# A change to a kernel

A Trainium2 kernel in Tile. Each change is traced through the code before it is run; then its result is given, and at the end why.

## The inputs

From the reference program:

~~~python
D_MODEL = 2048
BATCH = 1
SEQ = 256
DEPTH = 1
ATT_HEAD_DIM = 64
ATT_Q_HEADS = 16
ATT_KV_HEADS = 4
ATT_GROUP = ATT_Q_HEADS // ATT_KV_HEADS
WINDOW = 128
ATT_BLOCK = WINDOW
ATT_WIDTH = ATT_Q_HEADS * ATT_HEAD_DIM
KV_WIDTH = ATT_KV_HEADS * ATT_HEAD_DIM
POOL_WINDOWS = (2, 4, 8, 16)
POOL_GROUPS = len(POOL_WINDOWS)
POOL_WIDTH = D_MODEL // 2
POOL_GROUP_DIM = POOL_WIDTH // POOL_GROUPS
D_INNER = D_MODEL
SSM_HEAD_DIM = 64
SSM_HEADS = D_INNER // SSM_HEAD_DIM
SSM_GROUPS = 4
HEADS_PER_GROUP = SSM_HEADS // SSM_GROUPS
D_STATE = 128
CONV_K = 4
CHUNK = 128
CONV_CH = D_INNER + 2 * SSM_GROUPS * D_STATE
N_BRANCH = 3
D_FF = -(-8 * D_MODEL // (3 * 256)) * 256
EPS = 1e-6
IN_WIDTHS = (ATT_WIDTH, KV_WIDTH, KV_WIDTH, POOL_WIDTH, D_INNER, CONV_CH, SSM_HEADS, N_BRANCH * D_MODEL)
IN_COLS = sum(IN_WIDTHS)
kernel_name = 'hybrid_gated_swa_pool_ssd_block'
_drawn_inputs = setup_inputs
def setup_inputs(seed: int = 0) -> dict:
    key = jax.random.key(seed)
    ks = jax.random.split(key, 24)
    f32 = jnp.float32
    def nrm(k, shape, scale):
        return jax.random.normal(k, shape, f32) * scale
    dt0 = jnp.exp(jax.random.uniform(ks[6], (DEPTH, SSM_HEADS), f32, np.log(1e-3), np.log(1e-1)))
    dt_bias = dt0 + jnp.log(-jnp.expm1(-dt0))
    a_log = jnp.log(jax.random.uniform(ks[7], (DEPTH, SSM_HEADS), f32, 1.0, 16.0))
    return {
        'x': nrm(ks[0], (BATCH, SEQ, D_MODEL), 1.0),
        'ln1_w': 1.0 + nrm(ks[1], (DEPTH, D_MODEL), 0.05),
        'w_in': nrm(ks[2], (DEPTH, D_MODEL, IN_COLS), D_MODEL ** -0.5),
        'attn_sink': nrm(ks[3], (DEPTH, ATT_Q_HEADS), 0.5),
        'conv_w': nrm(ks[4], (DEPTH, CONV_K, CONV_CH), CONV_K ** -0.5),
        'conv_b': nrm(ks[5], (DEPTH, CONV_CH), 0.02),
        'dt_bias': dt_bias,
        'a_log': a_log,
        'd_skip': 1.0 + nrm(ks[8], (DEPTH, SSM_HEADS), 0.1),
        'ssm_norm_w': 1.0 + nrm(ks[9], (DEPTH, D_INNER), 0.05),
        'pool_w': nrm(ks[10], (DEPTH, POOL_GROUPS, POOL_GROUP_DIM, POOL_GROUP_DIM), POOL_GROUP_DIM ** -0.5),
        'pool_scale': 1.0 + nrm(ks[11], (DEPTH, POOL_WIDTH), 0.1),
        'w_attn_br': nrm(ks[12], (DEPTH, ATT_WIDTH, D_MODEL), ATT_WIDTH ** -0.5),
        'w_pool_br': nrm(ks[13], (DEPTH, POOL_WIDTH, D_MODEL), POOL_WIDTH ** -0.5),
        'w_ssm_br': nrm(ks[14], (DEPTH, D_INNER, D_MODEL), D_INNER ** -0.5),
        'w_out': nrm(ks[15], (DEPTH, D_MODEL, D_MODEL), D_MODEL ** -0.5),
        'ln2_w': 1.0 + nrm(ks[16], (DEPTH, D_MODEL), 0.05),
        'w_gate_up': nrm(ks[17], (DEPTH, D_MODEL, 2 * D_FF), D_MODEL ** -0.5),
        'w_down': nrm(ks[18], (DEPTH, D_FF, D_MODEL), D_FF ** -0.5),
        'final_w': 1.0 + nrm(ks[19], (D_MODEL,), 0.05),
    }
def setup_inputs(seed=0):
    import zlib
    import numpy as np
    out = dict(_drawn_inputs(seed))
    spreads = {}
    factors = {'attn_sink': 8.0, 'conv_b': 4.188}
    for name, (base, spread) in spreads.items():
        noise = np.random.default_rng([zlib.crc32(name.encode()), seed]).standard_normal(out[name].shape)
        drawn = base * np.exp(spread * noise) if base else spread * noise
        out[name] = __import__('jax').numpy.asarray(drawn.astype(out[name].dtype))
    for name, factor in factors.items():
        out[name] = (out[name] * factor).astype(out[name].dtype)
    return out
~~~

## The kernel

This version passes the check below. Parts that the changes do not touch are left out, as marked.

~~~python
from collections import deque
from contextlib import ExitStack
import numpy as np
import concourse.bass as bass
import concourse.tile as tile
from concourse import mybir
from concourse._compat import with_exitstack
F32 = mybir.dt.float32
F32R = mybir.dt.float32r
AF = mybir.ActivationFunctionType
ALU = mybir.AluOpType
AX = mybir.AxisListType
P = 128
D = 2048
SEQ = 256
T = SEQ // P
EPS = 1e-6
KD = D // P
HD = 64
KVH = 4
QG = 4
C_Q = 0
C_K = 1024
C_V = 1280
C_U = 1536
C_Z = 2560
C_XBC = 4608
C_DT = 7680
C_G = 7712
NB = 512
POOL_WINDOWS = (2, 4, 8, 16)
PADW = 16
SSM_HEADS = 32
GROUPS = 4
HPG = 8
DFF = 5632
FB = DFF // NB
SHARE = 1.4 / 1024
FF_PARTS = (range(0, 4), range(4, 8), range(8, FB))
NEG = -1e30
K_LE = 0
K_GT = 128
K_MC = 256
K_MP = 384
K_IV = 512
K_N = K_IV + 4 * PADW
def constants():
    c = np.zeros((P, K_N), np.float32)
    r = np.arange(P)
    c[:, K_LE:K_LE + P] = r[:, None] <= r[None, :]
    c[:, K_GT:K_GT + P] = r[:, None] > r[None, :]
    c[:, K_MC:K_MC + P] = np.where(r[None, :] > r[:, None], 0.0, NEG)
    c[:, K_MP:K_MP + P] = np.where(r[None, :] <= r[:, None], 0.0, NEG)
    for g, w in enumerate(POOL_WINDOWS):
        n = np.minimum(np.arange(PADW) + 1, w).astype(np.float32)
        c[:, K_IV + g * PADW:K_IV + (g + 1) * PADW] = np.float32(1.0) / n
    return np.concatenate([np.eye(P, dtype=np.float32), c], axis=1)
@with_exitstack
def hybrid_block(ctx: ExitStack, tc: tile.TileContext, ins, out):
    nc = tc.nc
    pe, dve, act, pool, sp = nc.tensor, nc.vector, nc.scalar, nc.gpsimd, nc.sync
    const = ctx.enter_context(tc.tile_pool(name="const", bufs=1))
    wpool = ctx.enter_context(tc.tile_pool(name="wpool", bufs=1))
    work = ctx.enter_context(tc.tile_pool(name="work", bufs=1))
    small = ctx.enter_context(tc.tile_pool(name="small", bufs=1))
    dram = ctx.enter_context(tc.tile_pool(name="dram", bufs=1, space=bass.MemoryType.DRAM))
    early_pool = ExitStack()
    early = early_pool.enter_context(tc.tile_pool(name="early", bufs=1))
    ps_acc = ctx.enter_context(tc.tile_pool(name="ps_acc", bufs=4, space=bass.MemoryType.PSUM))
    ps_tr = ctx.enter_context(tc.tile_pool(name="ps_tr", bufs=2, space=bass.MemoryType.PSUM))
    ps_sm = ctx.enter_context(tc.tile_pool(name="ps_sm", bufs=2, space=bass.MemoryType.PSUM))
    def k4(shape, dt=F32, name="k4"):
        return work.tile([P, *shape], dt, tag="k4", name=name, bufs=22)
    def k2(shape, dt=F32, name="k2", tag="k2", bufs=6):
        return work.tile([P, *shape], dt, tag=tag, name=name, bufs=bufs)
    def k1(shape, dt=F32, name="k1", tag="k1", bufs=6):
        return early.tile([P, *shape], dt, tag=tag, name=name, bufs=bufs)
    def tiny(shape, name, bufs=2):
        return small.tile([P, *shape], F32, tag=name, name=name, bufs=bufs)
    def acc():
        return ps_acc.tile([P, NB], F32, tag="acc", name="acc")
    def tr():
        return ps_tr.tile([P, NB], F32, tag="tr", name="tr")
    def sm():
        return ps_sm.tile([P, NB], F32, tag="sm", name="sm")
    def bc(ap, shape):
        while ap.ndim < len(shape):
            ap = ap.unsqueeze(ap.ndim)
        return ap.broadcast_to(shape)
    tasks = deque()
    spare = [0.0]
    def later(fn, cost=0.0):
        tasks.append((fn, cost))
    def pause(cost):
        tasks.append((lambda: None, cost))
    def side(share):
        spare[0] = min(spare[0] + share, 4.0)
        if tasks and spare[0] > 0:
            fn, cost = tasks.popleft()
            spare[0] -= cost
            fn()
    def finish_tasks():
        while tasks:
            tasks.popleft()[0]()
        spare[0] = 0.0
    def split(src, hi, lo, scale=None):
        if scale is None:
            a = act.copy(hi, src)
            b = dve.tensor_tensor(lo, src, hi.bitcast(F32), ALU.subtract)
        else:
            a = act.activation(hi, src, AF.Copy, scale=scale)
            b = dve.scalar_tensor_tensor(lo, src, scale, hi.bitcast(F32), ALU.mult, ALU.subtract)
        return a.ins, b.ins
    def weights(loads, shape, pieces=2):
        raw = wpool.tile([P, *shape], F32, tag="raw", name="raw", bufs=3)
        for to, src in loads:
            sp.dma_start(to(raw), src)
        n, cols = shape
        parts = []
        for h in range(pieces):
            a, b = h * (n // pieces), (h + 1) * (n // pieces)
            hi = wpool.tile([P, b - a, cols], F32R, tag="whi", name="whi", bufs=5)
            lo = wpool.tile([P, b - a, cols], F32R, tag="wlo", name="wlo", bufs=5)
            split(raw[:, a:b], hi, lo)
            parts.append((a, b, hi, lo))
        return parts
    def rows(w, k0, n, c0, cols):
        return w[k0 * P:(k0 + n) * P, c0:c0 + cols].rearrange("(k p) c -> p k c", p=P)
    def turned(w, k0, n, c0, cols):
        return [
            (b, w[(k0 + b) * P:(k0 + b + 4) * P, c0:c0 + cols].rearrange("(p k) c -> p k c", k=4))
            for b in range(0, n, 4)
        ]
    def turned_loads(w, k0, c0, cols):
        return lambda i, n: [
            ((lambda r, b=b: r[:, b:b + 4, :]), src) for b, src in turned(w, k0 + i, n, c0, cols)
        ]
    class Pairs:
        def __init__(self, n, name):
            self.t = [k4([2, 2, SEQ], F32R, name) for _ in range(n // 2)]
        def need(self, k):
            pass
        def both(self, k):
            return self.t[k // 2][:, k % 2].rearrange("p a s -> p (a s)")
        def hi(self, k):
            return self.t[k // 2][:, k % 2, 0, :]
        def lo(self, k):
            return self.t[k // 2][:, k % 2, 1, :]
    class Parts:
        def __init__(self, n, name):
            self.waiting = set()
            self.t = [
                (k4([4, SEQ], F32R, f"{name}_hi"), k4([4, SEQ], F32R, f"{name}_lo")) for _ in range(n // 4)
            ]
        def need(self, k):
            while k // 4 in self.waiting:
                tasks.popleft()[0]()
        def hi(self, k):
            return self.t[k // 4][0][:, k % 4, :]
        def lo(self, k):
            return self.t[k // 4][1][:, k % 4, :]
        def two(self, k):
            hi, lo = self.t[k // 4]
            return hi[:, k % 4:k % 4 + 2, :], lo[:, k % 4:k % 4 + 2, :]
    def three(o, xh, xl, yh, yl, first, last):
        pe.matmul(o, lhsT=xh, rhs=yh, start=first, stop=False)
        pe.matmul(o, lhsT=xh, rhs=yl, start=False, stop=False)
        pe.matmul(o, lhsT=xl, rhs=yh, start=False, stop=last)
    def tokens_block(a, nk, loads_of, cols, accs=None):
        accs = accs or [acc() for _ in range(T)]
        step = 8 if cols <= 256 else 4
        for i in range(0, nk, step):
            n = min(step, nk - i)
            a.need(i)
            pieces = weights(loads_of(i, n), [n, cols])
            for s, e, hi, lo in pieces:
                for t in range(T):
                    tok = slice(t * P, (t + 1) * P)
                    for j in range(e - s):
                        k = i + s + j
                        three(
                            accs[t][:, :cols], a.hi(k)[:, tok], a.lo(k)[:, tok], hi[:, j, :], lo[:, j, :],
                            k == 0, k == nk - 1,
                        )
                side((e - s) * cols * SHARE)
        return accs
    def plain_loads(w, k0, c0, cols):
        return lambda i, n: [(lambda r: r[:, :, :], rows(w, k0 + i, n, c0, cols))]
    def block_forms(a, pairs):
        out = {}
        def forms_of(p):
            y = k2([2, T, P], F32, "fy")
            for k in range(2):
                dve.tensor_tensor(
                    y[:, k].rearrange("p t s -> p (t s)"),
                    a.hi(2 * p + k).bitcast(F32), a.lo(2 * p + k).bitcast(F32), ALU.add,
                )
            f = k2([4, P], F32, "ff4")
            dve.tensor_tensor(f[:, 1], y[:, 0, 1], y[:, 1, 1], ALU.subtract)
            dve.tensor_tensor(f[:, 2], f[:, 1], y[:, 0, 0], ALU.subtract)
            dve.tensor_tensor(f[:, 0], f[:, 2], y[:, 1, 0], ALU.add)
            dve.tensor_tensor(f[:, 3], y[:, 0, 0], y[:, 0, 1], ALU.subtract)
            t = late.tile([P, 2, 4, P], F32R, tag="forms", name="forms", bufs=4)
            split(f, t[:, 0], t[:, 1])
            out[p] = t
        for p in pairs:
            later(lambda p=p: forms_of(p), 3.0)
        return out
    def block_loads(w, k, cols, moved):
        k0 = k // 4 * 4
        return [
            (
                (lambda r, j=j: r[:, 2 * j:2 * j + 2, :]),
                turned(w, k0, 4, c, NB)[0][1][:, k - k0:k - k0 + 2, :] if moved else rows(w, k, 2, c, NB),
            )
            for j, c in enumerate(cols)
        ]
    def block_weights(loads):
        raw = late.tile([P, 4, NB], F32, tag="sraw", name="sraw", bufs=1)
        for to, src in loads:
            sp.dma_start(to(raw), src)
        vu = late.tile([P, 2, NB], F32, tag="vu", name="vu", bufs=1)
        out = []
        def part(src):
            hi = wpool.tile([P, 2, NB], F32R, tag="whi", name="whi", bufs=5)
            lo = wpool.tile([P, 2, NB], F32R, tag="wlo", name="wlo", bufs=5)
            split(src, hi, lo)
            out.extend((hi[:, i], lo[:, i]) for i in range(2))
        part(raw[:, 0:2])
        dve.tensor_tensor(vu, raw[:, 0::3], raw[:, 2:3].broadcast_to([P, 2, NB]), ALU.add)
        part(vu)
        dve.tensor_tensor(raw[:, 2], vu[:, 0], raw[:, 3], ALU.add)
        dve.tensor_tensor(raw[:, 0], raw[:, 2], raw[:, 1], ALU.add)
        part(raw[:, 0::2])
        hi = late.tile([P, NB], F32R, tag="shi", name="shi", bufs=2)
        lo = late.tile([P, NB], F32R, tag="slo", name="slo", bufs=2)
        split(raw[:, 3], hi, lo)
        out.append((hi, lo))
        return out
    def two_blocks(a, forms, w, k0, cols, nk, moved=True):
        if forms is None:
            q2, q4, q3, q8 = tr(), tr(), sm(), sm()
            seven, s1, u2, u3, s5 = [], None, None, None, None
        else:
            q1, q7, q5, q6 = tr(), tr(), sm(), sm()
            q2, q4, q3, q8 = acc(), acc(), acc(), acc()
            seven = [0, 1]
        plain = list(range(len(seven), nk // 2))
        share = len(plain) // max(len(seven), 1)
        order = [] if seven else plain
        for i, p in enumerate(seven):
            order += [p] + plain[i * share:(i + 1) * share]
        for p in order:
            ka, kb = 2 * p, 2 * p + 1
            a.need(ka)
            if p in seven:
                while p not in forms:
                    tasks.popleft()[0]()
                f = forms[p]
                b11, b21, v, u, z, w_, b22 = block_weights(block_loads(w, k0 + ka, cols, moved))
                first, last = p == seven[0], p == seven[-1]
                tok = [slice(t * P, (t + 1) * P) for t in range(T)]
                def form(i):
                    return f[:, 0, i], f[:, 1, i]
                def tile_(k, t):
                    return a.hi(k)[:, tok[t]], a.lo(k)[:, tok[t]]
                for q, x, y, ends in (
                    (q1, tile_(ka, 0), b11, True),
                    (q7, form(3), u, True),
                    (q5, form(1), v, True),
                    (q6, form(2), w_, True),
                    (q2, tile_(kb, 0), b21, False),
                    (q4, tile_(kb, 1), z, False),
                    (q3, form(0), b22, False),
                ):
                    three(q, *x, *y, first, last and ends)
                if last:
                    s1, u2, u3, s5 = (k2([NB], F32, n) for n in ("s1", "u2", "u3", "s5"))
                    act.copy(s1, q1)
                    dve.tensor_tensor(u2, q6, s1, ALU.add)
                    dve.tensor_tensor(u3, q7, u2, ALU.add)
                    dve.tensor_tensor(s5, q5, u2, ALU.subtract)
                    dve.tensor_tensor(u2, q5, u3, ALU.subtract)
            else:
                for j, (_, _, hi, lo) in enumerate(weights(block_loads(w, k0 + ka, cols, moved), [4, NB])):
                    for t in range(T):
                        q = ((q2, q4), (q3, q8))[j][t]
                        for k in range(2):
                            xh, xl = a.hi(ka + k)[:, t * P:(t + 1) * P], a.lo(ka + k)[:, t * P:(t + 1) * P]
                            three(
                                q, xh, xl, hi[:, k], lo[:, k],
                                (q is q8 or not seven) and p == plain[0] and k == 0, p == plain[-1] and k == 1,
                            )
                    side(0.9 * 1024 * SHARE)
        return ((q2, s1), (q4, u3)), ((q3, s5), (q8, u2))
    def channels_piece(accs, a, k0, hi, lo):
        for j in range(hi.shape[1]):
            k = k0 + j
            for c in range(2):
                cols = slice(c * P, (c + 1) * P)
                pe.matmul(accs[c], lhsT=hi[:, j, cols], rhs=a.both(k), start=k == 0, stop=False)
                pe.matmul(accs[c][:, :SEQ], lhsT=lo[:, j, cols], rhs=a.hi(k), start=False, stop=k == KD - 1)
    def channels_sums(accs):
        sums = []
        for a_ in accs:
            s_ = k1([SEQ], F32, "cs", "cs", 3)
            act.copy(s_, a_[:, SEQ:])
            dve.tensor_tensor(s_, a_[:, :SEQ], s_, ALU.add)
            sums.append(s_)
        return sums
    def channels_block(a, loads_of):
        accs = [acc() for _ in range(2)]
        for i in range(0, KD, 8):
            for s, e, hi, lo in weights(loads_of(i), [8, 256]):
                channels_piece(accs, a, i + s, hi, lo)
                side((e - s) * 256 * SHARE)
        return channels_sums(accs)
    def plain_loads_c(w, c0):
        return lambda i: [(lambda r: r[:, :, :], rows(w, i, 8, c0, 256))]
    w_in = ins["w_in"][0]
    x_in = ins["x"][0].rearrange("(t p) c -> p t c", p=P)
    ones = const.tile([P, P], F32, name="ones")
    pool.memset(ones, 1.0)
    def keep_warm(n):
        p = sm()
        for _ in range(n):
            pe.matmul(p[:, :P], lhsT=ones, rhs=ones, start=True, stop=True)
    keep_warm(9)
    ident = const.tile([P, P], F32, name="ident")
    cst = early.tile([P, K_N], F32, name="cst")
# ... lines 331 to 333 left out
    VEC = {}
# ... lines 335 to 338 left out
    def vec_load(name):
        a, n = VEC[name]
        pool.dma_start(vec[a:a + n, 0, :], ins[name][0].rearrange("(a c) -> a c", c=P))
    act.dma_start(ident, ins["cst"][:, :P])
    ln1 = k2([P], F32, "ln1")
    act.dma_start(ln1[:KD, :], ins["ln1_w"][0].rearrange("(a c) -> a c", c=P))
    act.activation(tiny([1], "junk1"), ones[:, :1], AF.Square)
    vecs = const.tile([P, n_vec + 96], F32, name="vecs")
    vt = sm()
    ln1c = const.tile([P, KD], F32, name="ln1c")
    pe.transpose(vt[:, :KD], ln1[:KD, :], ident[:KD, :KD])
    dve.tensor_copy(ln1c, vt[:, :KD])
    def vcol(name, i):
        return vecs[:, VEC[name][0] + i:VEC[name][0] + i + 1]
    def convw(tap, i):
        c = n_vec + tap * 24 + i
        return vecs[:, c:c + 1]
    def rsqrt(ss, n, shape, name, more=EPS):
        v = tiny(shape, f"{name}_v", 1)
        r = tiny(shape, f"{name}_r", 1)
        q = tiny(shape, f"{name}_q", 1)
        dve.tensor_scalar(v, ss, 1.0 / n, more, ALU.mult, ALU.add)
        act.activation(r, v, AF.Sqrt)
        dve.reciprocal(r, r)
        dve.scalar_tensor_tensor(q, r, -0.5, r, ALU.mult, ALU.mult)
        dve.tensor_tensor(q, q, v, ALU.mult)
        dve.scalar_tensor_tensor(r, q, 1.5, r, ALU.add, ALU.mult)
        return r
    def transposed(block, k0, dst, scale=None):
        for kk in range(0, 4, 2):
            p = tr().rearrange("p (k s) -> p k s", k=2)
            for k in range(2):
                for t in range(T):
                    pe.transpose(
                        p[:, k, t * P:(t + 1) * P], block[:, t, (kk + k) * P:(kk + k + 1) * P], ident
                    )
            if scale is None:
                hi, lo = dst.two(k0 + kk)
                last = split(p, hi, lo)
            else:
                for k in range(2):
                    kt = k0 + kk + k
                    last = split(p[:, k, :], dst.hi(kt), dst.lo(kt), scale(kt))
        return last
    def turn(block, k0, dst, scale=None, queue=sp):
        mid = k4([4, T, P], F32, "mid")
        dst.waiting.add(k0 // 4)
        def move():
            for i in range(4):
                for j in range(4):
                    queue.dma_start(mid[32 * j:32 * j + 32, i], block[32 * i:32 * i + 32, :, j * P:(j + 1) * P])
        def parts():
            tt = k4([4, SEQ], F32, "tt")
            for t in range(T):
                dve.transpose(
                    tt.rearrange("p k (t i s) -> p t i k s", t=T, i=4)[:, t],
                    mid[:, :, t].rearrange("p i (c k) -> p i k c", k=4),
                )
            if scale is None:
                hi, lo = dst.t[k0 // 4]
                split(tt, hi, lo)
            else:
                for k in range(4):
                    split(tt[:, k, :], dst.hi(k0 + k), dst.lo(k0 + k), scale(k0 + k))
            dst.waiting.discard(k0 // 4)
        later(move)
        pause(5.0 if queue is sp else 7.0)
        later(parts, 3.8)
    h = Pairs(KD, "h")
    ss1 = tiny([T, 4], "ss1", 1)
    h_last = []
    def h_chunk(j):
        h_last[:] = transposed(xs4[j], 4 * j, h, lambda k: ln1c[:, k:k + 1])
    def x_squares(j):
        for t in range(T):
            junk = k2([NB], F32, "junk")
            if t:
                act.activation(junk, xs4[j][:, t, :], AF.Square, accum_out=ss1[:, t, j:j + 1])
            else:
                dve.scalar_tensor_tensor(
                    junk, xs4[j][:, t, :], 1.0, xs4[j][:, t, :], ALU.mult, ALU.mult, accum_out=ss1[:, t, j:j + 1]
                )
    le = cst[:, K_LE:K_LE + P]
    heads = const.tile([P, 3, SSM_HEADS], F32, name="heads")
    sink = const.tile([P, 16], F32, name="sink")
    nsink = const.tile([P, 16], F32, name="nsink")
    upto = const.tile([P, T, SSM_HEADS], F32, name="upto")
    upto_rows = dram.tile([T, SSM_HEADS, P], F32, name="upto_rows")
    rst = const.tile([P, SEQ], F32, name="rst")
    for name in VEC:
        vec_load(name)
    pool.dma_start(vec[:96, 1, :], ins["conv_w"][0].rearrange("k (a c) -> (k a) c", c=P))
    for i, name in enumerate(("dt_bias", "a_log", "d_skip")):
        pool.dma_start(heads[:, i, :], ins[name][0].partition_broadcast(P))
    pool.dma_start(sink, ins["attn_sink"][0].partition_broadcast(P))
    pool.dma_start(cst, ins["cst"][:, P:])
    norms = const.tile([P, 2, KD], F32, name="norms")
    for i, name in enumerate(("ssm_norm_w", "ln2_w")):
        pool.dma_start(
            norms[:, i].rearrange("p (b k) -> p b k", k=4),
            ins[name][0].rearrange("(b p k) -> p b k", p=P, k=4),
        )
    def vdt_loads(i, n):
        return [
            (lambda r: r[:, :, 0:256], rows(w_in, i, n, C_V, 256)),
            (lambda r: r[:, :, 256:288], rows(w_in, i, n, C_DT, 32)),
        ]
    vdt, kb = [acc() for _ in range(T)], [sm() for _ in range(2)]
    def vdt_piece(i, n):
        for s, e, hi, lo in weights(vdt_loads(i, n), [n, 288]):
            for t in range(T):
                tok = slice(t * P, (t + 1) * P)
                for j in range(e - s):
                    k = i + s + j
                    three(
                        vdt[t][:, :288], h.hi(k)[:, tok], h.lo(k)[:, tok], hi[:, j, :], lo[:, j, :],
                        k == 0, k == KD - 1,
                    )
    def k_piece(i):
        for s, e, hi, lo in weights([(lambda r: r[:, :, :], rows(w_in, i, 4, C_K, 256))], [4, 256], 1):
            channels_piece(kb, h, i, hi, lo)
    with tc.manual_schedule(engines={sp.engine}):
        sp.dma_start(xs4[0][:, :, :256], x_in[:, :, 0:256])
        sp.dma_start(xs4[0][:, :, 256:], x_in[:, :, 256:NB])
        h_chunk(0)
        keep_warm(4)
        vdt_piece(0, 2)
        vdt_piece(2, 2)
        for j in range(4):
# ... lines 468 to 470 left out
            if j < 3:
                sp.dma_start(xs4[j + 1], x_in[:, :, (j + 1) * NB:(j + 2) * NB])
                h_chunk(j + 1)
                vdt_piece(4 * (j + 1), 4)
# ... lines 475 to 478 left out
    for t in range(T):
        dve.tensor_scalar(diag[:, t, :], ident, rstd1[:, t:t + 1], None, ALU.mult)
    rp = tr()
    pe.matmul(rp[:, :SEQ], lhsT=ones, rhs=diag.rearrange("p a b -> p (a b)"), start=True, stop=True)
    dve.tensor_copy(rst, rp[:, :SEQ])
    v = early.tile([P, T, 256], F32, tag="v", name="v", bufs=1)
    dt_in = tiny([T, SSM_HEADS], "dt_in", 1)
    for t, a in enumerate(vdt):
        act.mul(v[:, t, :], a[:, 0:256], rstd1[:, t:t + 1])
        dve.scalar_tensor_tensor(
# ... lines 489 to 494 left out
    def times():
# ... lines 496 to 501 left out
        with tc.issue_after(first.ins):
            ea = const.tile([P, SSM_HEADS], F32, name="ea")
            act.activation(ea, heads[:, 1, :], AF.Exp)
        dve.tensor_scalar(s_, e_, 2.0, None, ALU.add)
        dve.reciprocal(s_, s_)
        dve.tensor_tensor(s_, s_, e_, ALU.mult)
# ... lines 508 to 510 left out
        for m in range(top - 4, 0, -2):
            dve.tensor_tensor(pl, pl, s2, ALU.mult)
            dve.tensor_scalar(pl, pl, 2.0 / m, None, ALU.add)
        dve.tensor_tensor(pl, pl, s_, ALU.mult)
        done = dve.scalar_tensor_tensor(dt, dt_in, 0.0, pl, ALU.max, ALU.add)
        dve.scalar_tensor_tensor(dta, dt, -1.0, ea.unsqueeze(1).broadcast_to([P, *hs]), ALU.mult, ALU.mult)
        with tc.issue_after(done.ins):
            dve.tensor_scalar(nsink, sink, -1.0, None, ALU.mult)
    def times_sums():
# ... lines 520 to 535 left out
    def vec_turn():
        vt2 = sm()
        pe.transpose(vt2[:, :n_vec], vec[:n_vec, 0, :], ident[:n_vec, :n_vec])
        pe.transpose(vt2[:, P:P + 96], vec[:96, 1, :], ident[:96, :96])
        dve.tensor_copy(vecs[:, :n_vec], vt2[:, :n_vec])
        dve.tensor_copy(vecs[:, n_vec:], vt2[:, P:P + 96])
# ... lines 542 to 559 left out
    def att_scores(j):
        for n in range(T):
# ... lines 562 to 564 left out
            S = k4([QG, w], F32, "S")
# ... lines 566 to 599 left out
    def att_turn(j, n):
        for s in range(n + 1):
            p = tr()
            for i in range(QG):
                pe.transpose(p[:, i * P:(i + 1) * P], att_s[j, n][:, i, s * P:(s + 1) * P], ident)
            pt = k2([QG, P], F32, "pt")
            (act.copy if s else dve.tensor_copy)(pt.rearrange("p a b -> p (a b)"), p)
            att_p[j, n, s] = pt.rearrange("p (i two) q -> p two i q", two=2)
# ... lines 608 to 626 left out
        later(lambda j=j: (att_turn(j, 0), att_turn(j, 1)), 1.2)
        later(lambda j=j: att_values(j), 0.6)
    done = [0]
    def note():
        done[0] = 1
    later(note)
    def conv(a, ci, dst):
        x = k1([SEQ], F32, "cx", "cv", 4)
        c = k1([SEQ], F32, "cv", "cv", 4)
        dve.tensor_tensor(x, a[:, :SEQ], rst, ALU.mult)
        act.activation(c, x, AF.Identity, scale=convw(3, ci), bias=vcol("conv_b", ci))
        for tap in (2, 1, 0):
            d = 3 - tap
            dve.scalar_tensor_tensor(
                c[:, d:], x[:, :SEQ - d], convw(tap, ci), c[:, d:], ALU.mult, ALU.add
            )
        act.activation(dst, c, AF.Silu)
    BT, CT = [], []
# ... lines 645 to 650 left out
    def mix_rows(g):
        for c in range(T):
            mt = mix[c, g] = k4([HPG, P], F32, "mt")
            pool.dma_start(
                mt.rearrange("p a b -> p (a b)"),
                upto_rows[c, g * HPG:(g + 1) * HPG, :].rearrange("h l -> (h l)").partition_broadcast(P),
            )
    def mix_decays(c, g):
        mt = mix[c, g]
        for i in range(HPG):
            k = g * HPG + i
            act.activation(mt[:, i, :], mt[:, i, :], AF.Relu, scale=-1.0, bias=upto[:, c, k:k + 1])
        act.activation(mt, mt, AF.Exp, scale=-1.0)
    def mix_product(c, g):
        tok = slice(c * P, (c + 1) * P)
        p = sm()
        pe.matmul(p[:, :P], lhsT=BT[g][:, tok], rhs=CT[g][:, tok], start=True, stop=True)
        cb = k1([P], F32, "cb", "cb", 2)
        dve.tensor_tensor(cb, p[:, :P], le, ALU.mult)
        mt = mix[c, g]
        dve.tensor_tensor(mt, mt, cb.unsqueeze(1).broadcast_to([P, HPG, P]), ALU.mult)
    bnat = early.tile([P, GROUPS, P], F32, tag="bnat", name="bnat", bufs=1)
    def b_turn():
        p = tr()
        for g in range(GROUPS):
            pe.transpose(p[:, g * P:(g + 1) * P], BT[g][:, :P], ident)
        act.copy(bnat.rearrange("p a b -> p (a b)"), p)
# ... lines 678 to 680 left out
    def heads_of(ap):
        return ap.rearrange("p (h d) -> p h d", h=HPG)
    def ssd_turn(g, xT, rows_):
        src = xT.rearrange("p k (c j t) -> p c k j t", c=T, j=4)
        to = ys[g].rearrange("p c (k i s) -> p c k i s", k=4, i=4)
        for i in rows_:
            for j in range(4):
                dve.transpose(to[32 * j:32 * j + 32, :, :, i, :], src[32 * i:32 * i + 32, :, :, j, :])
    def ssd_x(c, g):
        yv = heads_of(ys[g][:, c, :])
        xdt = xdts[c, g] = k2([HPG, HD], F32, "xdt")
        dve.tensor_tensor(xdt, yv, bc(dt[:, c, g * HPG:(g + 1) * HPG], hv), ALU.mult)
        pool.tensor_tensor(yv, yv, bc(heads[:, 2, g * HPG:(g + 1) * HPG], hv), ALU.mult)
    def ssd_diag(c, g):
        p = sm()
        xdt, mt = xdts[c, g], mix[c, g]
        for i in range(HPG):
            pe.matmul(p[:, i * HD:(i + 1) * HD], lhsT=mt[:, i, :], rhs=xdt[:, i, :], start=True, stop=True)
        dve.tensor_tensor(ys[g][:, c, :], p, ys[g][:, c, :], ALU.add)
        if c == 0:
            dve.tensor_tensor(xdt, xdt, bc(dec[:, 1, g * HPG:(g + 1) * HPG], hv), ALU.mult)
    def ssd_state(g):
        p = sm()
        pe.matmul(p, lhsT=bnat[:, g, :], rhs=xdts[0, g].rearrange("p a b -> p (a b)"), start=True, stop=True)
        st = sts[g] = k2([NB], F32, "st")
        act.copy(st, p)
    def ssd_off(g):
        p = sm()
        pe.matmul(p, lhsT=CT[g][:, P:], rhs=sts[g], start=True, stop=True)
        off = k2([HPG, HD], F32, "off")
        dve.tensor_tensor(off, heads_of(p), bc(dec[:, 0, g * HPG:(g + 1) * HPG], hv), ALU.mult)
        yv = heads_of(ys[g][:, 1, :])
        pool.tensor_tensor(yv, yv, off, ALU.add)
    later(b_turn)
    for g in range(GROUPS):
        xT = k4([4, SEQ], F32, "xT")
        for b in range(2):
            for c, a in enumerate(channels_block(h, plain_loads_c(w_in, C_XBC + 512 * g + 256 * b))):
                conv(a, 4 * g + 2 * b + c, xT[:, 2 * b + c, :])
            spare[0] -= 3.4
        def start(g=g, xT=xT):
            ys.append(k4([T, NB], F32, "y"))
            ssd_turn(g, xT, (0, 1))
        later(lambda g=g: mix_rows(g))
        later(start, 2.7)
        later(lambda g=g: mix_decays(0, g))
        later(lambda g=g, xT=xT: ssd_turn(g, xT, (2, 3)), 2.7)
        later(lambda g=g: mix_product(0, g), 1.4)
        later(lambda g=g: (mix_decays(1, g), ssd_x(0, g)), 0.6)
        later(lambda g=g: (mix_product(1, g), ssd_x(1, g)), 2.0)
        later(lambda g=g: ssd_diag(0, g), 1.2)
        later(lambda g=g: (ssd_diag(1, g), ssd_state(g)), 0.6)
        later(lambda g=g: ssd_off(g), 0.6)
    m4 = []
    def gate(br, j):
        sg = k4([T, NB], F32, "sg")
        for t, a in enumerate(tokens_block(h, KD, plain_loads(w_in, 0, C_G + br * D + j * NB, NB), NB)):
            act.activation(sg[:, t, :], a, AF.Sigmoid, scale=rstd1[:, t:t + 1])
        return sg
    def two_gates(br, j):
        c0 = C_G + br * D + j * NB
        return [gate_of(sums) for sums in two_blocks(h, h_forms, w_in, 0, (c0, c0 + NB), KD, False)]
    def gate_of(sums):
        sg = k4([T, NB], F32, "sg")
        for t, (q, more) in enumerate(sums):
            dve.tensor_tensor(more, q, more, ALU.add)
            act.activation(sg[:, t, :], more, AF.Sigmoid, scale=rstd1[:, t:t + 1])
        return sg
    def branch(br, j, a_parts, w, sg, banks=None):
        if br == 0:
            m4.append(k4([T, NB], F32, "m"))
        nk = w.shape[0] // P
        for t, a in enumerate(tokens_block(a_parts, nk, plain_loads(w, 0, j * NB, NB), NB, banks)):
            if br == 0:
                dve.tensor_tensor(m4[j][:, t, :], a, sg[:, t, :], ALU.mult)
            else:
                dve.tensor_tensor(sg[:, t, :], a, sg[:, t, :], ALU.mult)
                pool.tensor_tensor(m4[j][:, t, :], m4[j][:, t, :], sg[:, t, :], ALU.add)
    def two_branches(j, sgs):
        for n, sums in enumerate(two_blocks(ssm, s_forms[0], ins["w_ssm_br"][0], 0, (j * NB, (j + 1) * NB), KD)):
            for t, (q, more) in enumerate(sums):
                dve.tensor_tensor(more, q, more, ALU.add)
                dve.tensor_tensor(more, more, sgs[n][:, t, :], ALU.mult)
                dve.tensor_tensor(m4[j + n][:, t, :], m4[j + n][:, t, :], more, ALU.add)
    for j in range(4):
        sg = gate(0, j)
        while not done[0]:
            tasks.popleft()[0]()
        branch(0, j, att, ins["w_attn_br"][0], sg)
    finish_tasks()
    po = Parts(8, "po")
    def pool_mix(pair):
        pw = ins["pool_w"][0].rearrange("g (c p) d -> p (g c) d", p=P)
        g0 = pair[0][0]
        w2 = weights([(lambda r: r[:, :, :], pw[:, 2 * g0:2 * g0 + 4])], [4, 256])
        for (g, mhi, mlo), (_, _, wh, wl) in zip(pair, w2):
            p = sm().rearrange("p (k s) -> p k s", k=2)
            for d in range(2):
                cols = slice(d * P, (d + 1) * P)
                for c in range(2):
                    three(p[:, d, :], wh[:, c, cols], wl[:, c, cols], mhi[:, c, :], mlo[:, c, :], c == 0, c == 1)
            for d in range(2):
                k = 2 * g + d
                split(p[:, d, :], po.hi(k), po.lo(k), vcol("pool_scale", k))
    pair = []
    for g, win in enumerate(POOL_WINDOWS):
        U = k4([2, PADW + SEQ], F32, "U")
        pool.memset(U[:, :, :PADW], 0.0)
        for c, a in enumerate(channels_block(h, plain_loads_c(w_in, C_U + 256 * g))):
            dve.tensor_tensor(U[:, c, PADW:], a[:, :SEQ], rst, ALU.mult)
        src, sh = U, 1
        while sh < win:
            s = k4([2, PADW + SEQ], F32, "Us")
            lo_ = 2 * sh - 1
            pool.tensor_tensor(s[:, :, lo_:], src[:, :, lo_:], src[:, :, lo_ - sh:PADW + SEQ - sh], ALU.add)
            src, sh = s, 2 * sh
        mx = k2([2, SEQ], F32, "mx")
        sv = src[:, :, PADW:]
        dve.scalar_tensor_tensor(mx, sv, 1.0 / win, U[:, :, PADW:], ALU.mult, ALU.subtract)
        fx = tiny([2, PADW], "fx")
        iv = cst[:, K_IV + g * PADW:K_IV + (g + 1) * PADW].unsqueeze(1).broadcast_to([P, 2, PADW])
        dve.tensor_tensor(fx, sv[:, :, :PADW], iv, ALU.mult)
        dve.tensor_tensor(mx[:, :, :PADW], fx, U[:, :, PADW:2 * PADW], ALU.subtract)
        hi, lo = k2([2, SEQ], F32R, "mx_hi"), k2([2, SEQ], F32R, "mx_lo")
        split(mx, hi, lo)
        pair.append((g, hi, lo))
        if g % 2:
            pause(9.0)
            later(lambda pair=pair: pool_mix(pair), 2.4)
            pair = []
    sg = gate(1, 0)
    finish_tasks()
    early_pool.close()
    late = ctx.enter_context(tc.tile_pool(name="late", bufs=1))
    h_forms = block_forms(h, (0, 1))
    branch(1, 0, po, ins["w_pool_br"][0], sg)
    sgs = two_gates(1, 1)
    branch(1, 1, po, ins["w_pool_br"][0], sgs[0], [tr(), tr()])
    branch(1, 2, po, ins["w_pool_br"][0], sgs[1], [sm(), sm()])
    ssg = tiny([T, GROUPS], "ssg", 1)
    ssm = Parts(KD, "ssm")
    s_forms = []
    def gated(g, accs, in_place=False):
        for t, a in enumerate(accs):
            sz = a if in_place else k2([NB], F32, "sz")
            act.activation(sz, a, AF.Silu, scale=rstd1[:, t:t + 1])
            dve.tensor_tensor(ys[g][:, t, :], ys[g][:, t, :], sz, ALU.mult)
            junk = k2([NB], F32, "junk")
            act.activation(junk, ys[g][:, t, :], AF.Square, accum_out=ssg[:, t, g:g + 1])
        def finish():
            rstd = rsqrt(ssg[:, :, g], NB, [T], "rsg")
            for t in range(T):
                dve.tensor_scalar(ys[g][:, t, :], ys[g][:, t, :], rstd[:, t:t + 1], None, ALU.mult)
        later(finish, 1.5)
        turn(ys[g], 4 * g, ssm, lambda k: norms[:, 0, k:k + 1], pool)
        if g == 0:
            s_forms.append(block_forms(ssm, (0, 1)))
    both = two_blocks(h, h_forms, w_in, 0, (C_G + D + 3 * NB, C_Z), KD, False)
    sg = gate_of(both[0])
    for q, more in both[1]:
        dve.tensor_tensor(more, q, more, ALU.add)
    gated(0, [more for _, more in both[1]], True)
    branch(1, 3, po, ins["w_pool_br"][0], sg, [tr(), tr()])
    for g in range(1, GROUPS):
        gated(g, tokens_block(h, KD, plain_loads(w_in, 0, C_Z + g * NB, NB), NB))
    sgs = two_gates(2, 0)
    finish_tasks()
    two_branches(0, sgs)
    sgs = two_gates(2, 2)
    mp = Parts(KD, "mp")
    for j in range(2):
        turn(m4[j], 4 * j, mp, queue=pool)
    two_branches(2, sgs)
    for j in range(2, 4):
        turn(m4[j], 4 * j, mp, queue=pool)
    x2 = []
    for j in range(4):
        xj = k4([T, NB], F32, "x2")
        pool.dma_start(xj, x_in[:, :, j * NB:(j + 1) * NB])
        x2.append(xj)
    ss2 = tiny([T, 4], "ss2", 1)
    x2p = Parts(KD, "x2p")
    forms = []
    def residual(j, accs):
        for t, a in enumerate(accs):
            dve.tensor_tensor(x2[j][:, t, :], a, x2[j][:, t, :], ALU.add)
            junk = k2([NB], F32, "junk")
            act.activation(junk, x2[j][:, t, :], AF.Square, accum_out=ss2[:, t, j:j + 1])
        turn(x2[j], 4 * j, x2p, lambda k: norms[:, 1, k:k + 1], pool)
        if j == 0:
            forms.append(block_forms(x2p, (0, 1)))
    w_out = ins["w_out"][0]
    for n, sums in enumerate(two_blocks(mp, None, w_out, 0, (0, NB), KD)):
        residual(n, [q for q, _ in sums])
    for j in range(2, 4):
        residual(j, tokens_block(mp, KD, turned_loads(w_out, 0, j * NB, NB), NB))
    ssum2 = tiny([T], "ssum2", 1)
    dve.tensor_reduce(ssum2, ss2, AX.X, ALU.add)
    rstd2 = rsqrt(ssum2, D, [T], "rs2")
    wgu, wd = ins["w_gate_up"][0], ins["w_down"][0]
    fw = []
    ss3 = tiny([T, 4], "ss3", 1)
    def down(j, c0, cols, i, accs):
        for t, a in enumerate(accs):
            x_ = x2[j][:, t, c0:c0 + cols]
            dve.tensor_tensor(x_, a[:, :cols], x_, ALU.add)
            if i is not None:
                junk = k2([cols], F32, "junk")
                act.activation(junk, x_, AF.Square, accum_out=ss3[:, t, i:i + 1])
                for c in range(c0, c0 + cols, 256):
                    dve.tensor_tensor(
                        x2[j][:, t, c:c + 256], x2[j][:, t, c:c + 256], fw[(j * NB + c) // 256], ALU.mult
                    )
    for some in FF_PARTS:
        f = Parts(4 * len(some), "f")
        for i, b in enumerate(some):
            a_ = k4([T, NB], F32, "ff")
            gates, ups = two_blocks(x2p, forms[0], wgu, 0, (b * NB, DFF + b * NB), KD)
            for t, (q, more) in enumerate(gates):
                dve.tensor_tensor(more, q, more, ALU.add)
                act.activation(a_[:, t, :], more, AF.Silu, scale=rstd2[:, t:t + 1])
            if b == FB - 1:
                act.activation(tiny([1], "junk1"), a_[:, 1, :1], AF.Square)
                act.activation(tiny([1], "junk1"), rstd2[:, :1], AF.Sqrt)
            for t, (q, more) in enumerate(ups):
                dve.tensor_tensor(more, q, more, ALU.add)
                dve.scalar_tensor_tensor(
                    a_[:, t, :], more, rstd2[:, t:t + 1], a_[:, t, :], ALU.mult, ALU.mult
                )
            turn(a_, 4 * i, f)
            if i == 0:
                f_forms = block_forms(f, (0, 1))
        k0, nk = 4 * some[0], 4 * len(some)
        last = some[-1] == FB - 1
        if last:
            for i in range(2):
                fw4 = k4([4, 256], F32, "fw")
                sp.dma_start(
                    fw4.rearrange("p a c -> p (a c)"),
                    ins["final_w"][i * 1024:(i + 1) * 1024].partition_broadcast(P),
                )
                fw.extend(fw4[:, c, :] for c in range(4))
        for j in (0,) if last else (0, 2):
            sums = two_blocks(f, f_forms, wd, k0, (j * NB, (j + 1) * NB), nk)
            for n in range(2):
                for q, more in sums[n]:
                    dve.tensor_tensor(more, q, more, ALU.add)
            for n in range(2):
                down(j + n, 0, NB, j + n if last else None, [more for _, more in sums[n]])
    down(2, 0, NB, 2, tokens_block(f, nk, turned_loads(wd, k0, 2 * NB, NB), NB, [tr(), tr()]))
    down(3, 0, 256, 3, tokens_block(f, nk, turned_loads(wd, k0, 3 * NB, 256), 256, [sm(), sm()]))
    wl = []
    for i in range(0, nk, 8):
        n = min(8, nk - i)
        raw = wpool.tile([P, n, 256], F32, tag="raw", name="raw", bufs=3)
        for b, src in turned(wd, k0 + i, n, 3 * NB + 256, 256):
            sp.dma_start(raw[:, b:b + 4, :], src)
        for b in range(0, n, 4):
            hi, lo = k4([4, 256], F32R, "wl_hi"), k4([4, 256], F32R, "wl_lo")
            split(raw[:, b:b + 4], hi, lo)
            wl.append((hi, lo))
    part = tiny([T], "part", 1)
    dve.tensor_reduce(part, ss3, AX.X, ALU.add)
    dve.tensor_scalar(part, part, 1.0 / D, EPS, ALU.mult, ALU.add)
    halves = tiny([T], "halves", 1)
    dve.tensor_scalar(halves, part, -0.5, None, ALU.mult)
    out_v = out[0].rearrange("(t p) c -> p t c", p=P)
    for t in range(T):
        tok = slice(t * P, (t + 1) * P)
        o = acc()[:, :256]
        for k in range(nk):
            hi, lo = wl[k // 4]
            three(o, f.hi(k)[:, tok], f.lo(k)[:, tok], hi[:, k % 4, :], lo[:, k % 4, :], k == 0, k == nk - 1)
        x_ = x2[3][:, t, 256:]
        dve.tensor_tensor(x_, o, x_, ALU.add)
        junk = k2([256], F32, "junk")
        ss = tiny([1], "ss_last")
        dve.scalar_tensor_tensor(junk, x_, 1.0, x_, ALU.mult, ALU.mult, accum_out=ss)
        rstd, more = tiny([1], "rs3_r"), part[:, t:t + 1]
# ... lines 960 to 976 left out
_INS = [
# ... lines 978 to 981 left out
def kernel(**inputs):
# ... lines 983 to 988 left out
    for name, a in given.items():
        arrays[f"in_{name}_dram"] = a
        aps[name] = nc.dram_tensor(f"in_{name}_dram", a.shape, mybir.dt.from_np(a.dtype), kind="ExternalInput").ap()
    out = nc.dram_tensor("out_0_dram", (1, SEQ, D), F32, kind="ExternalOutput").ap()
# ... lines 993 to 997 left out
~~~

## The check

Each version is built for the chip and then run in the instruction-level simulator with its race detector on. The run must end, and the outputs must be finite and agree with the reference within bounds. A version can fail by a data race, a semaphore race, a deadlock, NaN or inf, wrong values, a read of memory that it has not written, or a refusal by the build. The simulator fills memory that was never written with NaN and refuses most reads of bytes that still belong to an earlier tile. Tile gives a tile its slot at its first write; tiles of one tag take their slots in the order in which the code first writes them, while other ready work may be reordered; a deadlock over slots is found when the kernel is built.

## Change 1, to the kernel above

~~~diff
--- before.py
+++ after.py
@@ -237,14 +237,13 @@
         split(raw[:, 3], hi, lo)
         out.append((hi, lo))
         return out
-    def two_blocks(a, forms, w, k0, cols, nk, moved=True):
+    def two_blocks(a, forms, w, k0, cols, nk, moved=True, seven=(0, 1)):
         if forms is None:
             q2, q4, q3, q8 = tr(), tr(), sm(), sm()
             seven, s1, u2, u3, s5 = [], None, None, None, None
         else:
             q1, q7, q5, q6 = tr(), tr(), sm(), sm()
             q2, q4, q3, q8 = acc(), acc(), acc(), acc()
-            seven = [0, 1]
         plain = list(range(len(seven), nk // 2))
         share = len(plain) // max(len(seven), 1)
         order = [] if seven else plain
@@ -813,10 +812,15 @@
     early_pool.close()
     late = ctx.enter_context(tc.tile_pool(name="late", bufs=1))
     h_forms = block_forms(h, (0, 1))
+    po_forms = block_forms(po, (0,))
     branch(1, 0, po, ins["w_pool_br"][0], sg)
     sgs = two_gates(1, 1)
-    branch(1, 1, po, ins["w_pool_br"][0], sgs[0], [tr(), tr()])
-    branch(1, 2, po, ins["w_pool_br"][0], sgs[1], [sm(), sm()])
+    w_po = ins["w_pool_br"][0]
+    for n, sums in enumerate(two_blocks(po, po_forms, w_po, 0, (NB, 2 * NB), 8, False, (0,))):
+        for t, (q, more) in enumerate(sums):
+            dve.tensor_tensor(more, q, more, ALU.add)
+            dve.tensor_tensor(more, more, sgs[n][:, t, :], ALU.mult)
+            pool.tensor_tensor(m4[1 + n][:, t, :], m4[1 + n][:, t, :], more, ALU.add)
     ssg = tiny([T, GROUPS], "ssg", 1)
     ssm = Parts(KD, "ssm")
     s_forms = []
@@ -841,8 +845,12 @@
         dve.tensor_tensor(more, q, more, ALU.add)
     gated(0, [more for _, more in both[1]], True)
     branch(1, 3, po, ins["w_pool_br"][0], sg, [tr(), tr()])
-    for g in range(1, GROUPS):
-        gated(g, tokens_block(h, KD, plain_loads(w_in, 0, C_Z + g * NB, NB), NB))
+    both = two_blocks(h, h_forms, w_in, 0, (C_Z + NB, C_Z + 2 * NB), KD, False, (0,))
+    for n, sums in enumerate(both):
+        for q, more in sums:
+            dve.tensor_tensor(more, q, more, ALU.add)
+        gated(1 + n, [more for _, more in sums], True)
+    gated(3, tokens_block(h, KD, plain_loads(w_in, 0, C_Z + 3 * NB, NB), NB, [tr(), tr()]))
     sgs = two_gates(2, 0)
     finish_tasks()
     two_branches(0, sgs)
~~~

### Trace

1. The hunks in order.
 - `two_blocks` gains `seven=(0, 1)` and loses the local list. Touched: the split of pairs into `seven` and `plain`, and the start/stop flags on q1 to q8.
 - `po_forms = block_forms(po, (0,))`: one queued task, two "k2" tiles, one more "forms" tile (bufs=4).
 - Branches (1,1) and (1,2) become one `two_blocks` over `w_po`, nk=8. Banks are 2 tr, 2 sm, 4 acc. Results go through "k2" into `m4[1]` and `m4[2]`.
 - Gates z1 and z2 become one `two_blocks` on `h` with `seven=(0,)`, followed by two in-place `gated` calls. z3 stays in `tokens_block`, now on tr banks. The number and position of `side` calls change, and so does the moment when tasks using "k4" (bufs=22) are traced.

2. Do the flags hold for a single pair? With `seven=(0,)` and nk=8: plain=[1,2,3], share=3, order=[0,1,2,3]. At p=0 `first` and `last` are both True. q1, q7, q5, q6 get start and stop. q2, q4, q3 start with stop False. At p=1, k=0 only q8 starts, by `(q is q8 or not seven) and p == plain[0]`. p=3, k=1 stops all four. Each accumulator has its own bank, so a start clears nobody else's bits, as the Trainium skill's page on PSUM requires. For nk=16: plain=1..7, share=7, order 0..7. With `forms` None the name is rebound to `[]`. The flags are right.

3. Are operands and values right? `po` is filled by `pool_mix`, natural order, so `moved=False` with `rows` matches the old `plain_loads`. `sgs[0]` and `sgs[1]` are the gates of columns 1 and 2, and `m4[1 + n]` agrees. Each DVE add has one PSUM input; the Pool op reads only SBUF `more` and `m4`. In the z call `C_Z + NB` and `C_Z + 2*NB` belong to ys[1] and ys[2], matching `gated(1 + n)`. po_forms reads `po.hi(0)`, `po.hi(1)`, written by `pool_mix` before `early_pool.close()`.

4. Forms slots: first writes run h0, h1, po0, s0, s1, five tiles for four slots. po0's last reader is the po `two_blocks`, traced before s0 or s1, so s1 can have that slot while h0 and h1 stay. For "k2", s1, u2, u3, s5 hold four while `forms_of` needs fy and ff4: six of six, and a second `forms_of` reuses released ones. Neither blocks.

5. Which "k4" tiles live around the z gates? `h` 8 (Pairs(16)), m4 4, ys 4, po 4 until `branch(1, 3, ...)`, ssm 2 per chunk once written, sg up to 2. A `turn` adds mid, which ends ys[g] after the move DMAs, then tt, which ends mid, then hi and lo while tt is still read. The final standing set after `two_gates(2, 0)` with all ssm chunks done is h 8 + m4 4 + ssm 8 + sgs 2 = 22, exactly full. Hence the question: is the last chunk's `parts` traced before the two sg tiles are written?

6. Spare before the new z call. The queue is empty over many sides before `gated(0)`, so spare is 4.0. In `branch(1, 3, ...)`, four sides of 2*512*1.4/1024 = 1.4: finish0 leaves 2.5; move0 leaves 3.9; the capped 4.0 minus pause 7.0 is -3.0; then -1.6. Left in the queue: parts0 (3.8), s0 (3.0), s1 (3.0).

7. New z1/z2 call: 7 plain pairs, 14 sides of 1.26. -0.34; 0.92, parts0, -2.88; -1.62; -0.36; 0.90, s0, -2.10; -0.84; 0.42, s1, -2.58; -1.32; -0.06; then an empty queue climbs to 4.0. Only now do `gated(1)` and `gated(2)` queue finish, move, pause, parts each: eight tasks together.

8. z3 `tokens_block`: 8 sides of 1.4. finish1, 2.5; move1, 3.9; pause1, -3.0; -1.6; -0.2; 1.2, parts1, -2.6; -1.2; 0.2, finish2, -1.3. `gated(3)` appends its four tasks. Queue: move2, pause2, parts2, finish3, move3, pause3, parts3.

9. `two_gates(2, 0)`: default `seven`, 6 plain pairs, 12 sides of 1.26. -0.04; 1.22, move2; 2.48, pause2, -4.52; -3.26; -2.00; -0.74; 0.52, parts2, -3.28; -2.02; -0.76; 0.50, finish3, -1.00; 0.26, move3; 1.52, pause3, -5.48. The sides are spent and parts3 is still queued. `h` is Pairs, whose `need` does nothing, so nothing else pops it. Then `gate_of` runs twice and writes two "k4" sg tiles; `finish_tasks()` runs parts3 only afterwards.

10. The same count for the code before the change, to test the method. Three `tokens_block` calls of 8 sides each came before `gated(3)`. The first ran parts0, s0, s1; the second finish1 to parts1; the third finish2 to parts2, ending near -2.4. In `two_gates(2, 0)`: -1.14; 0.12, finish3; -0.12 region; move3; pause3, about -4.6; then 0.44 at the ninth side, parts3. It fell before the sg writes, with sides left over even if rounding at a spare near zero shifts one pop. That order peaks at 22 and fits; the new order differs just there.

11. Slots at parts3 in the new version: h 8 + m4 4 + ssm chunks 0 to 2, 6 + sgs 2 = 20, and mid = 21; ys are all gone. tt makes 22; mid is then released, 21. The `split` for k=0 first writes hi: 22. `dst.lo` then needs a 23rd slot.

12. Can something release one? tt is read by all four `split` calls, so it lives past the first lo write. hi and the ssm tiles are needed by `two_branches(0, sgs)`. The sg tiles end only when that block's sums are multiplied, and its plain pairs 6 and 7 read ssm chunk 3, including the missing lo. m4 is updated there and later. `h` ends at `two_gates(2, 2)`; could that run ahead? Its q tiles use tags acc, tr and sm, first written in code order behind those of `two_branches(0, ...)`, whose four acc banks stay held until the sums complete. So no release can come. First writes of "k4" are in code order, so the sg tiles cannot yield to tt or lo either.

13. Remaining places: z3's `[tr(), tr()]` takes q1/q7's tr banks, released after the `act.copy` of q1 and the add on q7. In-place `gated` on `more` matches the earlier `gated(0, ..., True)`. m4 adds on Pool and DVE are ordered by Tile. No other fault there.

14. Weighing: flags, values, forms and PSUM close. The one fault is the slot cycle on "k4": the 23rd tile, ssm chunk 3's lo, waits for tiles freed only after work that writes or reads it. It follows from the trace order rather than timing, so the build should find it before any simulation. Forecast: deadlock.

Verdict before the run: it deadlocks (chance of passing: 5 in 100).

### Result

The version deadlocked.

~~~text
DeadlockException: Deadlock detected!
Tile ssm_lo_5074 (needed by I-6449, InstTensorScalarPtr from kernel.py::112) is waiting for a slot of tag 'k4' of pool 'work' (bufs=22); all of that tag's slots are held by h_110, h_111, h_112, h_113, h_114, h_115, h_116, h_117, m_2864, m_3188, m_3492, m_3706, sg_6435, sg_6440, ssm_hi_5067, ssm_hi_5069, ssm_hi_5071, ssm_hi_5073, ssm_lo_5068, ssm_lo_5070, ssm_lo_5072, tt_6445.
Tile sraw_6940 (needed by I-6941, InstDMACopy from kernel.py::221) is waiting for a slot of tag 'sraw' (without tag= or offset=, a tile's tag is its name) of pool 'late' (bufs=1); all of that tag's slots are held by sraw_6791.
Tile whi_6800 (needed by I-6802, InstTensorCopy from kernel.py::108) is waiting for a slot of tag 'whi' (without tag= or offset=, a tile's tag is its name) of pool 'wpool' (bufs=5); all of that tag's slots are held by whi_6704, whi_6708, whi_6739, whi_6743, whi_6795.
Tile acc_6787 (needed by I-6826, InstMatmult from kernel.py::166) is waiting for a slot of tag 'acc' (without tag= or offset=, a tile's tag is its name) of pool 'ps_acc' (bufs=4); all of that tag's slots are held by acc_6460, acc_6461, acc_6462, acc_6463.
Tile raw_6993 (needed by I-6994, InstDMACopy from kernel.py::117) is waiting for a slot of tag 'raw' (without tag= or offset=, a tile's tag is its name) of pool 'wpool' (bufs=3); all of that tag's slots are held by raw_6835, raw_6870, raw_6905.
If the tiles on a line above must be live at the same time, raise bufs= for their tag or give some of them another tag.
  line 1001, in kernel: with tile.TileContext(nc) as tc:
~~~

## Trying a fix

Steps 9, 11 and 12 found it: `ssm_lo_5074` is the 23rd "k4" tile against bufs=22, behind `sg_6435`, `sg_6440` and `tt_6445`. A repair must trace the last `parts` before either gate tile; draining between `two_blocks` and `gate_of` does so and keeps the overlap.

~~~diff
--- before.py
+++ after.py
@@ -852,6 +852,7 @@
         gated(1 + n, [more for _, more in sums], True)
     gated(3, tokens_block(h, KD, plain_loads(w_in, 0, C_Z + 3 * NB, NB), NB, [tr(), tr()]))
-    sgs = two_gates(2, 0)
+    both = two_blocks(h, h_forms, w_in, 0, (C_G + 2 * D, C_G + 2 * D + NB), KD, False)
     finish_tasks()
+    sgs = [gate_of(sums) for sums in both]
     two_branches(0, sgs)
     sgs = two_gates(2, 2)
~~~

At the drain "k4" holds h 8, m4 4, ssm 6 and mid: 19. tt makes 20, mid leaves, hi and lo make 21, tt leaves 20, and two sg tiles fill 22. The four held "k2" sums do not matter, since the last `parts` takes none. Later code starts with an empty queue, and the sides of the two blocks that follow lift spare back to 4.0 as before. A hidden race or value fault in the new blocks remains possible but unlikely. Chance of passing: 88 in 100.

The patched version passed the check.

The pass bears out that tracing the last `parts` before the gate tiles is enough. The sentence before the run that it must come before either gate tile is too strict: by the same count one gate tile could come first, since h 8, m4 4, ssm 6, one sg, tt, hi and lo make 22. The message also names a larger `bufs=` or another tag as ways out; neither was tried. The new two-block calls also ran within the bounds in the patched version, which was not run on a chip. The patch cures the fault and keeps the whole change. Against the kernel before the change it gives up popping that `parts` among the sides of `two_gates(2, 0)`; tag "k4" still fills to 22.

## Why change 1 failed

Tiles of one tag take their slots at first write, in the order in which the code writes them, so the build deadlocks when a tile needs a slot and every holder of one ends only after work that writes or reads that tile. The check's text states the slot rule. Before the change, the per-chunk z loop protected these lines: its sides drained chunks 1 and 2 in time for the final `parts` to precede the gate tiles.

On a chip. The build stops while the instructions are being ordered, so no program exists and nothing reaches a chip.

The trace in hindsight. The forecast was right, by the real cause. Step 9 decided it: "parts3 is still queued" when the `sg` tiles are written. Steps 11 and 12 hold: the message names the same 22 holders and the same missing `lo`. Recounting the spare values of steps 6 to 10 gives the same sums. The other waiting lines (`sraw`, `whi`, `acc`, `raw`) are likely later blocks queued behind the stuck one. The build stopped before flags and values (steps 2 and 3) could run; the patched version, which keeps both new blocks, ran them and passed.

To carry over. When a change moves work between blocks that drain a cost-budgeted task queue, replay the budget side by side and count whether each queued task's first writes still find slots beside the tiles of the same tag, traced earlier, that end only after that task's result is used.
